# A change to a kernel

A Trainium2 kernel in Tile for eight cores. Each change is traced through the code before it is run; then its result is given, and at the end why.

## The inputs

From the reference program:

~~~python
D_MODEL = 2048
BATCH = 1
SEQ = 512
DEPTH = 1
CHUNK = 64
N_BRANCH = 4
BRANCH_W = D_MODEL // 4
GMLP_BLOCK = 128
GMLP_GROUPS = 4
GMLP_GW = BRANCH_W // GMLP_GROUPS
HEAD_DIM = 64
N_Q_HEADS = BRANCH_W // HEAD_DIM
N_KV_HEADS = 2
Q_PER_KV = N_Q_HEADS // N_KV_HEADS
WINDOW = 128
WIN_CHUNKS = WINDOW // CHUNK
POOL_WINDOWS = (2, 4, 8, 16)
POOL_GROUPS = 4
POOL_GW = BRANCH_W // POOL_GROUPS
POOL_OUT_GW = D_MODEL // POOL_GROUPS
CONV_W = 31
D_FF = -(-8 * D_MODEL // (3 * 256)) * 256
IN_A = 2 * BRANCH_W
IN_B_Q = N_Q_HEADS * HEAD_DIM
IN_B_KV = N_KV_HEADS * HEAD_DIM
IN_B = IN_B_Q + 2 * IN_B_KV
IN_C = BRANCH_W
IN_D = 2 * BRANCH_W
D_IN = IN_A + IN_B + IN_C + IN_D
NEG = float(np.finfo(np.float32).min)
kernel_name = "hybrid_gated_parallel_mixers_chunk_causal"
_drawn_inputs = setup_float32
def setup_float32(seed: int = 0) -> dict:
    key = jax.random.key(0)
    ks = jax.random.split(key, 32)
    L, D = DEPTH, D_MODEL
    def nrm(k, shape, scale):
        return jax.random.normal(k, shape, jnp.float32) * scale
    def gain(k, shape):
        return 1.0 + nrm(k, shape, 0.05)
    return {
        "x": nrm(ks[0], (BATCH, SEQ, D), 1.0),
        "norm_mix_pre": gain(ks[1], (L, D)),
        "norm_mix_post": gain(ks[2], (L, D)),
        "norm_ffn_pre": gain(ks[3], (L, D)),
        "norm_ffn_post": gain(ks[4], (L, D)),
        "w_in": nrm(ks[5], (L, D, D_IN), D ** -0.5),
        "a_vnorm_g": gain(ks[6], (L, BRANCH_W)),
        "a_vnorm_b": nrm(ks[7], (L, BRANCH_W), 0.02),
        "a_w_s": nrm(ks[8], (L, GMLP_GROUPS, GMLP_BLOCK, GMLP_BLOCK), GMLP_BLOCK ** -0.5),
        "a_b_s": gain(ks[9], (L, GMLP_GROUPS, GMLP_BLOCK)),
        "a_w_out": nrm(ks[10], (L, BRANCH_W, D), BRANCH_W ** -0.5),
        "b_sinks": nrm(ks[11], (L, N_Q_HEADS), 0.5),
        "b_w_out": nrm(ks[12], (L, BRANCH_W, D), BRANCH_W ** -0.5),
        "c_w_map": nrm(ks[13], (L, POOL_GROUPS, POOL_GW, POOL_OUT_GW), POOL_GW ** -0.5),
        "c_scale": gain(ks[14], (L, D)),
        "d_w_dw": nrm(ks[15], (L, CONV_W, BRANCH_W), CONV_W ** -0.5),
        "d_b_dw": nrm(ks[16], (L, BRANCH_W), 0.02),
        "d_ln_g": gain(ks[17], (L, BRANCH_W)),
        "d_ln_b": nrm(ks[18], (L, BRANCH_W), 0.02),
        "d_w_out": nrm(ks[19], (L, BRANCH_W, D), BRANCH_W ** -0.5),
        "w_gate": nrm(ks[20], (L, N_BRANCH, D, D), D ** -0.5),
        "b_gate": nrm(ks[21], (L, N_BRANCH, D), 0.02),
        "w_o": nrm(ks[22], (L, D, D), D ** -0.5),
        "w_ffn_in": nrm(ks[23], (L, D, 2 * D_FF), D ** -0.5),
        "w_ffn_out": nrm(ks[24], (L, D_FF, D), D_FF ** -0.5),
    }
def setup_float32(seed=0):
    import zlib
    import numpy as np
    out = dict(_drawn_inputs(seed))
    spreads = {}
    factors = {'a_vnorm_g': 3.343,
     'a_vnorm_b': 8.0,
     'a_b_s': 3.03,
     'b_sinks': 8.0,
     'd_b_dw': 3.766,
     'd_ln_g': 2.732,
     'd_ln_b': 8.0,
     'b_gate': 8.0}
    for name, (base, spread) in spreads.items():
        noise = np.random.default_rng([zlib.crc32(name.encode()), seed]).standard_normal(out[name].shape)
        drawn = base * np.exp(spread * noise) if base else spread * noise
        out[name] = __import__('jax').numpy.asarray(drawn.astype(out[name].dtype))
    for name, factor in factors.items():
        out[name] = (out[name] * factor).astype(out[name].dtype)
    return out
def setup_inputs():
    return {k: jnp.asarray(v).astype(jnp.bfloat16) for k, v in setup_float32(0).items()}
~~~

## The kernel

This version passes the check below.

~~~python
import ml_dtypes
import numpy as np
import concourse.bass as bass
from concourse import mybir
AX = ("core_a", "core_b", "hbm")
G = [list(range(8))]
BF = mybir.dt.bfloat16
F32 = mybir.dt.float32
ACT = mybir.ActivationFunctionType
ALU = mybir.AluOpType
X = mybir.AxisListType.X
D = 2048
KB = 1024
def input_shard_spec():
    last = (None, None, AX)
    return {
        "w_in": last, "w_gate": (None, None, None, AX), "b_gate": last,
        "a_w_out": last, "b_w_out": last, "d_w_out": last, "w_o": last, "w_ffn_out": last,
        "c_scale": (None, AX), "norm_mix_post": (None, AX),
        "norm_ffn_pre": (None, AX), "norm_ffn_post": (None, AX),
    }
def _tables():
    band = np.zeros((8, 128, 4, 64), np.float32)
    for pid in range(8):
        for g, w in enumerate((2, 4, 8, 16)):
            for t in range(64):
                T = pid * 64 + t
                cnt = min(T + 1, w)
                for s in range(T - cnt + 1, T + 1):
                    row = s - pid * 64 if s >= pid * 64 else 64 + s - (pid - 1) * 64
                    band[pid, row, g, t] += 1.0 / cnt
                band[pid, t, g, t] -= 1.0
    par = np.ones((8, 128, 1), np.float32)
    par[0::2, 64:] = 0.0
    mask = np.zeros((8, 1, 4, 64), np.float32)
    mask[0] = -1e30
    return band.astype(ml_dtypes.bfloat16), par, mask.astype(ml_dtypes.bfloat16)
def kernel(tc, ins, outs):
    nc = tc.nc
    out = outs[0]
    I = ins
    pid = nc.sync.partition_id()
    pid_pe = nc.tensor.partition_id()
    band_np, par_np, mask_np = _tables()
    band_d = nc.inline_tensor(band_np)
    par_d = nc.inline_tensor(par_np)
    mask_d = nc.inline_tensor(mask_np)
    id_d = nc.inline_tensor(np.eye(128, dtype=np.float32).astype(ml_dtypes.bfloat16))
    import contextlib
    with contextlib.ExitStack() as st:
        P = st.enter_context(tc.sbuf_pool(name="sb", bufs=1))
        PP = st.enter_context(tc.tile_pool(name="ps", bufs=1, space=bass.MemoryType.PSUM))
        st.enter_context(tc.manual_schedule())
        def T(name, shape, dt, off):
            return P.tile(shape, dt, name=name, tag=name, offset=off)
        class Arena:
            def __init__(self, lo, hi):
                self.o, self.hi = lo, hi
            def __call__(self, name, shape, dt):
                n = int(np.prod(shape[1:])) * (2 if dt == BF else 4)
                t = T(name, shape, dt, self.o)
                self.o += (n + 31) // 32 * 32
                assert self.o <= self.hi, (name, self.o, self.hi)
                return t
        def ps_mm():
            return PP.tile([128, 512], F32, name="mm", tag="mm", bufs=4)
        def ps_mx():
            return PP.tile([128, 512], F32, name="mx", tag="mx", bufs=2)
        def ps_tr32():
            return PP.tile([128, 512], F32, name="tr32", tag="tr", bufs=2)
        def ps_tr():
            return PP.tile([128, 1024], BF, name="tr", tag="tr", bufs=2)
        V, S_, PL, PE, SP = nc.vector, nc.scalar, nc.gpsimd, nc.tensor, nc.sync
        r0 = Arena(0, 45 * KB)
        xt = [r0(f"xt{i}", [128, D], BF) for i in range(2)]
        r0.o = 24 * KB
        w_in = r0("w_in", [128, 16, 416], BF)
        zh = r0("zh", [128, 8, 416], BF)
        hT = T("hT", [128, 16, 256], BF, 45 * KB)
        h1 = T("h1", [128, 2, 16, 128], BF, 53 * KB)
        hx = T("hx", [128, 2, 2, 128], BF, 102 * KB)
        vro = T("vro", [2, 128], BF, 103 * KB + 128)
        gow = T("gow", [128, 2], F32, 103 * KB + 384)
        sto = T("sto", [128, 2], F32, 103 * KB)
        sti = T("sti", [128, 8, 2], F32, 103 * KB + 64)
        wg = T("wg", [128, 4, 16, 256], BF, 61 * KB)
        sg = T("sg", [128, 4, 2, 512], BF, 94 * KB)
        mo1 = T("mo1", [128, 8, 64], BF, 102 * KB)
        mo2 = T("mo2", [128, 8, 64], BF, 103 * KB)
        sq = T("sq", [128, D], BF, 104 * KB)
        mT1 = T("mT1", [128, 8, 8, 64], BF, 104 * KB)
        mT2 = T("mT2", [128, 8, 8, 64], BF, 112 * KB)
        mx = Arena(120 * KB, 144 * KB)
        dg = [T(f"dg{i}", [128, 31, 128], BF, o) for i, o in enumerate((144 * KB, 152 * KB))]
        prod = {g: T(f"prod{g}", [128, 31, 64], F32, o) for g, o in ((2, 160 * KB + 512), (3, 178688))}
        acc = {g: T(f"acc{g}", [128, 64], F32, o) for g, o in ((2, 160 * KB + 8448), (3, 186624))}
        rest = Arena(160 * KB + 512, 191 * KB)
        wo = rest("wo", [128, 16, 256], BF)
        wp = rest("wp", [128, 3, 4, 256], BF)
        yg_off = rest.o
        assert yg_off == 178688, yg_off
        yg = rest("yg", [128, 4, 256], F32)
        x1 = rest("x1", [128, 4, 256], F32)
        wc = rest("wc", [128, 256], BF)
        csc = rest("csc", [128, 256], BF)
        xs = rest("xs", [128, 4, 256], BF)
        ident = rest("ident", [128, 128], BF)
        vr = rest("vr", [16, 128], BF)
        vr2 = rest("vr2", [64, 128], BF)
        vT = rest("vT", [128, 48], F32)
        gpo = rest("gpo", [128, 256], BF)
        gfo = rest("gfo", [128, 256], BF)
        half = rest("half", [128, 2], F32)
        eps = rest("eps", [128, 1], F32)
        mkr = rest("mkr", [1, 8], BF)
        fnc = rest("fnc", [1, 16], BF)
        fnf = rest("fnf", [1, 8], F32)
        dmy = rest("dmy", [1, 8], F32)
        sm = rest("sm", [128, 96], F32)
        onr = rest("onr", [1, 128], BF)
        wrm = T("wrm", [128, 512], BF, 111 * KB)
        zsb = T("zsb", [64, 9, 416], BF, 112 * KB)
        dq = [T(f"dq{i}", [128, 128], BF, 110 * KB + 256 * i) for i in range(4)]
        rb = T("rb", [128, 512], BF, 108 * KB)
        aw = mx("aw", [64, 4, 128], BF)
        band = mx("band", [128, 4, 64], BF)
        vg = mx("vg", [128, 512], BF)
        vb = mx("vb", [128, 512], BF)
        snk = mx("snk", [128, 4], BF)
        wdw = mx("wdw", [31, 512], BF)
        par = mx("par", [128, 1], F32)
        mrow = mx("mrow", [1, 256], BF)
        bsr = mx("bsr", [128, 4, 64], BF)
        wdT = mx("wdT", [128, 4, 31], BF)
        w2f = mx("w2f", [128, 15], F32)
        kv = mx("kv", [128, 4, 2, 64], BF)
        qb = mx("qb", [128, 4, 2, 64], BF)
        wsT = mx("wsT", [128, 4, 64], BF)
        smc = [0]
        def small(n, name):
            t = sm[:, smc[0]:smc[0] + n]
            smc[0] += n
            assert smc[0] <= 96
            return t
        def rsqrt(dst, src, n, scale, eps):
            V.tensor_scalar(dst, src, scale, eps, ALU.mult, ALU.add)
            PL.tensor_tensor(dst, dst, half[0:dst.shape[0], 0:n], ALU.pow)
        class Exchange:
            def __init__(self, *outs_, n):
                self.cm = tc.collective(replica_groups=G, shared_outs=list(outs_), sems=n)
                self.cc = self.cm.__enter__()
                self.n, self.i = n, 0
            def send(self, *pairs, pat="R p f -> S p R f", kw="repeat"):
                cc, inc, sem = self.cc, 0, self.cc.sems[self.i]
                self.i += 1
                for d, s_ in pairs:
                    inc += cc.remote_dma_broadcast_einops(d, s_, remote_sem=sem, **{kw: pat})
                cc.wait_inc(sem, inc, acquire=[d for d, _ in pairs])
                if self.i == self.n:
                    self.cm.__exit__(None, None, None)
        xin = I["x"]
        w_in_v = I["w_in"][0, :, :].rearrange("(k p) c -> p k c", p=128)
        def load_x(t, c=slice(0, D)):
            SP.dma_start(out=xt[t][:, c], in_=xin[0, t * 128:(t + 1) * 128, c])
        def load_xs(t):
            SP.dma_start(out=xs[:, t:t + 2, :],
                         in_=xin[0, t * 128:(t + 2) * 128, bass.ds(pid * 256, 256)].rearrange("(t p) c -> p t c", p=128))
        def load_win(q):
            SP.dma_start(out=w_in[:, 4 * q:4 * q + 4, :], in_=w_in_v[:, 4 * q:4 * q + 4, :])
        nc.scalar.dma_start(out=ident[:], in_=id_d[:, :])
        nc.scalar.dma_start(out=vr[0:16, :], in_=I["norm_mix_pre"][0, :].rearrange("(k p) -> k p", p=128))
        nc.scalar.dma_start(out=wdw[:], in_=I["d_w_dw"][0, :, :])
        V.memset(wrm[:], 1.0)
        V.memset(dmy[:], 0.0)
        S_.activation(dmy[:], dmy[:], ACT.Sqrt)
        V.memset(half[:], -0.5)
        V.memset(eps[:], 1e-6)
        V.memset(vr2[:], 0.0)
        V.memset(zsb[:, 0, :], 0.0)
        V.memset(onr[:], 1.0)
        PL.memset(qb[:], 0.0)
        exz = Exchange(h1[:], sti[:], zh[:], n=4)
        load_x(0, slice(0, 1024))
        load_x(0, slice(1024, 2048))
        load_win(0)
        load_x(1, slice(0, 1024))
        load_x(1, slice(1024, 2048))
        load_xs(2)
        SP.dma_start(out=vro[:], in_=I["norm_mix_pre"][0, bass.ds(pid * 256, 256)].rearrange("(k p) -> k p", p=128))
        load_win(1)
        load_win(2)
        load_win(3)
        p0 = (pid % 2) * 64
        def load_gate(b, q):
            SP.dma_start(out=wg[:, b, 8 * q:8 * q + 8, :],
                         in_=I["w_gate"][0, b, 1024 * q:1024 * q + 1024, :].rearrange("(k p) c -> p k c", p=128))
        tiny = [
            (vr2[18:26, :], I["b_gate"][0, :, :].rearrange("b (k p) -> (b k) p", p=128)),
            (vr2[16:18, :], I["norm_ffn_pre"][0, :].rearrange("(k p) -> k p", p=128)),
            (vr2[26:30, :], I["d_b_dw"][0, :].rearrange("(k p) -> k p", p=128)),
            (vr2[34:38, :], I["d_ln_g"][0, :].rearrange("(k p) -> k p", p=128)),
            (vr2[38:42, :], I["d_ln_b"][0, :].rearrange("(k p) -> k p", p=128)),
            (aw[:, :, 0:64], I["a_w_s"][0, :, bass.ds(p0, 64), bass.ds(p0, 64)].rearrange("g i j -> i g j")),
            (aw[:, :, 64:128], I["a_w_s"][0, :, bass.ds(p0, 64), 0:64].rearrange("g i j -> i g j")),
            (par[:], par_d[bass.ds(pid, 1), :, :].rearrange("o p c -> (o p) c")),
        ]
        for d, s_ in tiny:
            SP.dma_start(out=d, in_=s_)
        def fence(ap):
            SP.dma_start(out=fnc[0:1, 0:8], in_=ap)
        gT = vT[:, 0:16]
        r4 = small(4, "r4")
        ss4 = small(4, "ss4")
        def sqs(t):
            S_.activation(sq[:], xt[t][:], ACT.Square, accum_out=ss4[:, t:t + 1])
        def ms(t):
            V.tensor_scalar(ss4[:, t:t + 2], ss4[:, t:t + 2], 1.0 / D, 1e-6, ALU.mult, ALU.add)
            S_.activation(ss4[:, t:t + 2], ss4[:, t:t + 2], ACT.Sqrt)
        def rinv(t):
            V.reciprocal(r4[:, t:t + 2], ss4[:, t:t + 2])
            for u in range(t, t + 2):
                V.tensor_scalar(dq[u][:], ident[:], r4[:, u:u + 1], None, ALU.mult)
        def rbc(hf):
            rbp = ps_tr32()
            for t in range(2):
                PE.matmul(rbp[:, t * 128:t * 128 + 128], wrm[:, 0:128], dq[2 * hf + t][:], start=True, stop=True)
            V.tensor_copy(rb[:, hf * 256:hf * 256 + 256], rbp[:, 0:256])
        def hscale(k0, k1):
            hv = hT[:, k0:k1, :]
            V.tensor_tensor(hv, hv, rb[:, 0:256].unsqueeze(1).to_broadcast([128, k1 - k0, 256]), ALU.mult)
        def hscale1(t):
            hv = h1[:, t - 2, :, :]
            V.tensor_tensor(hv, hv, rb[:, t * 128:t * 128 + 128].unsqueeze(1).to_broadcast([128, 16, 128]), ALU.mult)
        def own():
            tr = ps_tr()
            PE.transpose(tr[0:128, 0:2], vro[0:2, :], ident[0:2, 0:2])
            V.tensor_copy(gow[:], tr[:, 0:2])
            tp = ps_tr32()
            for t in range(2):
                for kk in range(2):
                    o = (2 * t + kk) * 128
                    PE.matmul(tp[:, o:o + 128], xs[:, 2 + t, kk * 128:kk * 128 + 128], ident[:], start=True, stop=True)
            return tp
        def own_send(tp):
            for t in range(2):
                V.tensor_tensor(hx[:, t, :, :], tp[:, t * 256:t * 256 + 256].rearrange("p (k t) -> p k t", k=2),
                                gow[:].unsqueeze(2).to_broadcast([128, 2, 128]), ALU.mult)
                S_.activation(sq[:, 0:256], xs[:, 2 + t, :], ACT.Square, accum_out=sto[:, t:t + 1])
                exz.send((h1[:, t, :, :].rearrange("p (r k) t -> p r (k t)", k=2), hx[:, t, :, :].rearrange("p k t -> p (k t)")))
            exz.send((sti[:], sto[:]))
        def xpose(t, mid=None):
            for q in range(4):
                tp = ps_mm()
                for j in range(4):
                    k = q * 4 + j
                    PE.matmul(tp[:, j * 128:(j + 1) * 128], xt[t][:, k * 128:(k + 1) * 128],
                              ident[:], start=True, stop=True)
                if q == 0 and mid:
                    mid()
                V.tensor_tensor(hT[:, q * 4:q * 4 + 4, t * 128:(t + 1) * 128],
                                tp[:].rearrange("p (k t) -> p k t", k=4),
                                gT[:, q * 4:q * 4 + 4].unsqueeze(2).to_broadcast([128, 4, 128]), ALU.mult)
        zps = {}
        def zproj(t, ks=range(16)):
            if 0 in ks:
                zps[t] = ps_mx() if t < 2 else ps_mm()
            zp = zps[t]
            for k in ks:
                PE.matmul(zp[:, 0:416], hT[:, k, t * 128:(t + 1) * 128] if t < 2 else h1[:, t - 2, k, :], w_in[:, k, :], start=(k == 0), stop=(k == 15))
            if 15 in ks:
                zev(t, zp, 0, 416)
        def zev(t, zp, c0, c1):
            for h in range(2):
                S_.activation(zsb[:, 1 + h + 2 * t, c0:c1], zp[64 * h:64 * h + 64, 0:c1 - c0], ACT.Identity,
                              scale=r4[64 * h:64 * h + 64, t:t + 1])
        def zproj3():
            for c0 in (0, 224):
                zp = ps_mm()
                c1 = min(c0 + 224, 416)
                for k in range(16):
                    PE.matmul(zp[:, 0:c1 - c0], h1[:, 1, k, :], w_in[:, k, c0:c1], start=(k == 0), stop=(k == 15))
                zev(3, zp, c0, c1)
        def diag(g, eng, k0=0, k1=31):
            n = k1 - k0
            eng.tensor_tensor(dg[g][:, k0:k1, :], ident[:].unsqueeze(1).to_broadcast([128, n, 128]),
                              wdT[:, g, k0:k1].unsqueeze(2).to_broadcast([128, n, 128]), ALU.mult)
        wps = ps_mx()
        def warm(n):
            for _ in range(n):
                PE.matmul(wps[:], wrm[:, 0:128], wrm[:], start=True, stop=True)
        warm(6)
        def g_prep():
            tr = ps_tr()
            PE.transpose(tr[0:128, 0:16], vr[0:16, :], ident[0:16, 0:16])
            V.tensor_copy(gT, tr[:, 0:16])
        def conv_prep():
            tr = ps_tr()
            for g in range(4):
                PE.transpose(tr[:, g * 32:g * 32 + 31], wdw[:, g * 128:(g + 1) * 128], ident[0:31, 0:31])
            V.tensor_scalar(wdT[:], tr[:, 0:128].rearrange("p (g k) -> p g k", g=4)[:, :, 0:31], 0.5, None, ALU.mult)
            diag(0, PL)
        def vec_prep():
            tr = ps_tr()
            PE.transpose(tr[0:128, 0:64], vr2[0:64, :], ident[0:64, 0:64])
            V.tensor_copy(vT[:, 16:48], tr[:, 16:48])
            V.tensor_copy(w2f[:], wdT[:, 2, 16:31])
            V.tensor_scalar(vT[:, 18:26], vT[:, 18:26], 0.5, None, ALU.mult)
            tr = ps_tr()
            for g in range(4):
                PE.transpose(tr[:, g * 64:g * 64 + 64], aw[:, g, :], ident[0:64, 0:64])
            V.tensor_scalar(wsT[:], tr[:, 0:256].rearrange("p (g i) -> p g i", g=4), par[:, 0:1], None, ALU.mult)
        sqs(0)
        sqs(1)
        xpose(0, g_prep)
        conv_prep()
        zproj(0, range(4))
        warm(1)
        xpose(1)
        tp = own()
        zproj(1, range(4))
        zproj(0, range(4, 8))
        own_send(tp)
        SP.dma_start(out=fnf[0:1, 0:2], in_=sto[0:1, 0:2])
        for i in range(4):
            load_gate((0, 2)[i // 2], i % 2)
        load_xs(0)
        for d, s_ in (
            (mrow[:], mask_d[bass.ds(pid, 1), :, :, :].rearrange("o p g t -> (o p) (g t)")),
            (bsr[:], I["a_b_s"][0, :, bass.ds(p0, 64)].partition_broadcast(128)),
            (band[:], band_d[bass.ds(pid, 1), :, :, :].rearrange("o p g t -> (o p) g t")),
        ):
            SP.dma_start(out=d, in_=s_)
        SP.dma_start(out=wp[:, 0, :, :], in_=I["a_w_out"][0, :, :].rearrange("(k p) c -> p k c", p=128))
        diag(1, PL)
        ms(0)
        rinv(0)
        zproj(1, range(4, 8))
        zproj(0, range(8, 12))
        zproj(1, range(8, 12))
        zproj(0, range(12, 16))
        zproj(1, range(12, 16))
        rbc(0)
        V.tensor_reduce(ss4[:, 2:4], sti[:].rearrange("p r s -> p s r"), X, ALU.add)
        ms(2)
        hscale(0, 8)
        rinv(2)
        zproj(2)
        hscale(8, 16)
        zproj3()
        S_.activation(dmy[:], dmy[:], ACT.Gelu)
        exz.send((zh[0:64, :, :], zsb[:, 1:9, :]), (zh[64:128, :, :], zsb[:, 0:8, :]), pat="R P S F -> S P R F", kw="rearrange")
        def gate_gen():
            pend = []
            for hf in range(2):
                hs = slice(hf * 256, hf * 256 + 256)
                for b in (0, 2, 1, 3):
                    for ct in range(2):
                        ps = ps_mm()
                        for k in range(16):
                            PE.matmul(ps[:, 0:256], wg[:, b, k, ct * 128:(ct + 1) * 128],
                                      hT[:, k, :] if hf == 0 else h1[:, :, k, :], start=(k == 0), stop=(k == 15))
                            if k == 7 and pend:
                                pend.pop()()
                            if k < 15:
                                yield
                        def ev(ps=ps, b=b, ct=ct, hs=hs):
                            c = 18 + b * 2 + ct
                            S_.activation(sg[:, b, ct, hs], ps[:, 0:256], ACT.Tanh, scale=0.5, bias=vT[:, c:c + 1])
                        pend.append(ev)
                        yield
            while pend:
                pend.pop()()
        gg = gate_gen()
        filled = [0]
        def fill(n=10 ** 6):
            for _ in range(n):
                filled[0] += 1
                if next(gg, "end") == "end":
                    break
        fence(zh[0:1, 0, 0:8])
        SP.dma_start(out=vg[:], in_=I["a_vnorm_g"][0, :].partition_broadcast(128))
        SP.dma_start(out=vb[:], in_=I["a_vnorm_b"][0, :].partition_broadcast(128))
        for i in range(2):
            SP.dma_start(out=snk[64 * i:64 * i + 64, :],
                         in_=I["b_sinks"][0, :].rearrange("(p two) -> two p", two=2)[i, :].partition_broadcast(64))
        for i in range(2):
            load_gate(1, i)
        for i, nm in ((1, "b_w_out"), (2, "d_w_out")):
            SP.dma_start(out=wp[:, i, :, :], in_=I[nm][0, :, :].rearrange("(k p) c -> p k c", p=128))
        SP.dma_start(out=wc[:], in_=I["c_w_map"][0, bass.ds(pid // 2, 1), :, bass.ds((pid % 2) * 256, 256)].rearrange("o p c -> (o p) c"))
        SP.dma_start(out=csc[:], in_=I["c_scale"][0, :].partition_broadcast(128))
        for i in range(2):
            load_gate(3, i)
        wfa = [T(f"wfa{q}", [128, 4, 768], BF, q * 6 * KB) for q in range(4)]
        wfb = [T(f"wfb{q}", [128, 4, 640], BF, 24 * KB + q * 5 * KB) for q in range(4)]
        wf = I["w_ffn_in"]
        def load_cols(dst, q, c0, n, src):
            SP.dma_start(out=dst[q][:, :, c0:c0 + n],
                         in_=wf[0, 512 * q:512 * q + 512, bass.ds(pid * 704 + src, n)].rearrange("(k p) c -> p k c", p=128))
        def load_wfa(i):
            load_cols(wfa, i // 2, 384 * (i % 2), 384, 5632 * (i % 2))
        def load_wfb(q):
            load_cols(wfb, q, 0, 320, 384)
            load_cols(wfb, q, 320, 64, 5632 + 640)
            load_cols(wfb, q, 384, 256, 5632 + 384)
        z = zh[:].rearrange("p r c -> p (r c)")
        fill(8)
        rbc(1)
        vec_prep()
        hscale1(2)
        hscale1(3)
        fill(22)
        th = mx("th", [128, 512], BF)
        S_.activation(th[:], z[:, 2816:3328], ACT.Tanh, scale=0.5)
        ga = mx("ga", [128, 1024], BF)
        S_.activation(ga[:, 512:1024], z[:, 512:1024], ACT.Gelu)
        S_.activation(ga[0:64, 0:512], z[0:64, 0:512], ACT.Gelu)
        S_.activation(dmy[:], dmy[:], ACT.Exp)
        PL.tensor_copy(kv[:], z[:, 1536:1792].rearrange("p (a d) -> p a d", a=4).unsqueeze(2).to_broadcast([128, 4, 2, 64]))
        tr = ps_tr()
        for p in range(4):
            PE.transpose(tr[:, p * 64:p * 64 + 64], z[0:64, 1024 + p * 128:1152 + p * 128], ident[0:64, 0:64])
        for hh in range(2):
            V.tensor_copy(qb[64 * hh:64 * hh + 64, :, hh, :], tr[64 * hh:64 * hh + 64, 0:256].rearrange("p (g i) -> p g i", g=4))
        cp = ps_mx()
        for g in range(4):
            PE.matmul(cp[:, g * 64:g * 64 + 64], z[:, 1792 + g * 128:1920 + g * 128], band[:, g, :], start=True, stop=True)
        V.scalar_tensor_tensor(th[:], th[:], 1.0, z[:, 2304:2816], ALU.add, ALU.mult)
        fill(3)
        kT = mx("kT", [128, 2, 128], BF)
        tr = ps_tr()
        for v in range(2):
            PE.transpose(tr[:, v * 128:v * 128 + 128], kv[:, v, :, :].rearrange("p a d -> p (a d)"), ident[:])
        V.tensor_copy(kT[:], tr[:, 0:256].rearrange("p (v j) -> p v j", v=2))
        fill(6)
        tr = ps_tr()
        for g in range(4):
            PE.transpose(tr[:, g * 128:g * 128 + 128], th[:, g * 128:(g + 1) * 128], ident[:])
        yT = mx("yT", [128, 4, 128], BF)
        t4 = tr[:, 0:512].rearrange("p (g t) -> p g t", g=4)
        V.tensor_copy(yT[:, :, 0:64], t4[:, :, 64:128])
        V.tensor_copy(yT[:, :, 64:128], t4[:, :, 0:64])
        def taps(eng, g, a, b):
            w = yT[:, g, 34 + a:35 + a]
            w = bass.AP(w.tensor, w.offset, [w.ap[0], (1, b - a), (1, 64)])
            eng.tensor_tensor(prod[g][:, a:b, :], w, wdT[:, g, a:b].unsqueeze(2).to_broadcast([128, b - a, 64]), ALU.mult)
        def tap_sum(g, n):
            V.tensor_reduce(acc[g][:], prod[g][:, 0:n, :].rearrange("p k t -> p t k"), X, ALU.add)
            V.tensor_scalar(cvs[:, g, :], acc[g][:], vT[:, 26 + g:27 + g], None, ALU.add)
        taps(PL, 3, 16, 31)
        S_.copy(mo1[:, 4:8, :], cp[:, 0:256].rearrange("p (g t) -> p g t", g=4))
        for k in range(16, 31):
            S_.activation(prod[2][:, k, :], yT[:, 2, 34 + k:98 + k], ACT.Copy, scale=w2f[:, k - 16:k - 15])
        bst = mx("bst", [128, 6], F32)
        V.bn_stats(bst[:], ga[:, 512:1024])
        mv = mx("mv", [128, 2], F32)
        V.bn_aggr(mv[:], bst[:])
        rs = small(1, "rs")
        rsqrt(rs, mv[:, 1:2], 1, 1.0, 1e-5)
        taps(PL, 3, 0, 16)
        taps(PL, 2, 0, 16)
        fill(2)
        sc = ps_mx()
        for p in range(4):
            PE.matmul(sc[:, p * 128:(p + 1) * 128], qb[:, p, :, :].rearrange("p a d -> p (a d)"), kT[:, p // 2, :], start=(p == 0), stop=False)
        PE.matmul(sc[:].rearrange("p (a j) -> p a j", a=4)[:, :, 64:128], onr[:], mrow[:].rearrange("p (a j) -> p a j", a=4), start=False, stop=True)
        mxx = small(4, "mxx")
        V.tensor_reduce(mxx, sc[:].rearrange("p (a j) -> p a j", a=4), X, ALU.max)
        V.scalar_tensor_tensor(mxx, mxx, 0.125, snk[:], ALU.mult, ALU.max)
        nmx = small(4, "nmx")
        V.tensor_scalar(nmx, mxx, -1.0, None, ALU.mult)
        esk = small(4, "esk")
        V.tensor_tensor(esk, snk[:], nmx, ALU.add)
        sme = small(4, "sme")
        scs = mx("scs", [128, 4, 128], F32)
        for p in range(4):
            S_.activation(scs[:, p, :], sc[:, p * 128:(p + 1) * 128], ACT.Exp, scale=0.125, bias=nmx[:, p:p + 1], accum_out=sme[:, p:p + 1])
        S_.activation(esk, esk, ACT.Exp)
        cvs = mx("cvs", [128, 4, 64], BF)
        bsd = mx("bsd", [64, 6], F32)
        cvp = ps_mm()
        for g in range(2):
            o = g * 64
            for k in range(31):
                PE.matmul(cvp[:, o:o + 64], dg[g][:, k, :], yT[:, g, 34 + k:98 + k], start=(k == 0), stop=(k == 30))
        for g in range(2):
            S_.activation(cvs[:, g, :], cvp[:, g * 64:g * 64 + 64], ACT.Identity, bias=vT[:, 26 + g:27 + g])
        tr = ps_tr()
        for g in range(4):
            PE.transpose(tr[:, g * 64:g * 64 + 64], ga[0:64, g * 128:(g + 1) * 128], ident[0:64, 0:64])
        uT = mx("uT", [128, 256], BF)
        S_.copy(uT[:], tr[:, 0:256])
        mA = T("mA", [128, 8, 2, 512], BF, 144 * KB)
        exm = Exchange(mT1[:], mT2[:], mA[:], n=3)
        S_.activation(dmy[:], dmy[:], ACT.Silu)
        fill(4)
        vn = mx("vn", [128, 512], BF)
        V.tensor_scalar(vn[:], ga[:, 512:1024], mv[:, 0:1], rs, ALU.subtract, ALU.mult)
        V.tensor_tensor(vn[:], vn[:], vg[:], ALU.mult)
        V.tensor_tensor(vn[:], vn[:], vb[:], ALU.add)
        tap_sum(3, 31)
        V.tensor_tensor(sme, sme, esk, ALU.add)
        V.reciprocal(sme, sme)
        pb = mx("pb", [128, 4, 128], BF)
        V.tensor_tensor(pb[:], scs[:], sme.unsqueeze(2).to_broadcast([128, 4, 128]), ALU.mult)
        PL.tensor_tensor(prod[2][:, 0:15, :], prod[2][:, 0:15, :], prod[2][:, 16:31, :], ALU.add)
        fill(9)
        sv = ps_mx()
        for g in range(4):
            PE.matmul(sv[:, g * 64:g * 64 + 64], vn[:, g * 128:(g + 1) * 128], wsT[:, g, :], start=True, stop=True)
        fill(26)
        tr = ps_tr()
        for p in range(4):
            PE.transpose(tr[:, p * 128:p * 128 + 128], pb[:, p, :], ident[:])
        pT = mx("pT", [128, 4, 128], BF)
        S_.copy(pT[:], tr[:, 0:512].rearrange("p (a j) -> p a j", a=4))
        gmt = mx("gmt", [128, 256], F32)
        V.tensor_tensor(gmt[:], sv[:, 0:256], bsr[:].rearrange("p g i -> p (g i)"), ALU.add)
        V.tensor_tensor(mo1[:, 0:4, :].rearrange("p g i -> p (g i)"), gmt[:], uT[:], ALU.mult)
        exm.send((mT1[:].rearrange("p r b t -> p r (b t)"), mo1[:].rearrange("p b t -> p (b t)")))
        fill(7)
        op = ps_mx()
        for v in range(2):
            PE.matmul(op[:, v * 256:(v + 1) * 256], kv[:, 2 + v, :, :].rearrange("p a d -> p (a d)"),
                      pT[:, 2 * v:2 * v + 2, :].rearrange("p a j -> p (a j)"), start=True, stop=True)
        o4 = op[:].rearrange("p (a h q) -> p a h q", a=4, h=2)
        for hh in range(2):
            S_.copy(mo2[64 * hh:64 * hh + 64, 0:4, :], o4[64 * hh:64 * hh + 64, :, hh, :])
        tap_sum(2, 16)
        fill(6)
        trd = ps_tr()
        for g in range(4):
            PE.transpose(trd[0:64, g * 128:g * 128 + 128], cvs[:, g, :], ident[:])
        V.bn_stats(bsd[:], trd[0:64, 0:512])
        mvd = mx("mvd", [64, 2], F32)
        V.bn_aggr(mvd[:], bsd[:])
        rd = small(1, "rd")[0:64, :]
        rsqrt(rd, mvd[:, 1:2], 1, 1.0, 1e-5)
        V.tensor_tensor(wc[:], wc[:], csc[:], ALU.mult)
        yn = mx("yn", [64, 512], BF)
        V.tensor_scalar(yn[:], trd[0:64, 0:512], mvd[:, 0:1], rd, ALU.subtract, ALU.mult)
        fill(19)
        tr = ps_tr()
        for g in range(4):
            PE.transpose(tr[:, g * 64:g * 64 + 64], yn[:, g * 128:(g + 1) * 128], ident[0:64, 0:64])
        for g in range(4):
            S_.activation(mo2[:, 4 + g, :], tr[:, g * 64:g * 64 + 64], ACT.Silu, scale=vT[:, 34 + g:35 + g], bias=vT[:, 38 + g:39 + g])
        exm.send((mT2[:].rearrange("p r b t -> p r (b t)"), mo2[:].rearrange("p b t -> p (b t)")))
        fence(mo2[0:1, 7, 0:8])
        SP.dma_start(out=wo[:], in_=I["w_o"][0, :, :].rearrange("(k p) c -> p k c", p=128))
        SP.dma_start(out=gpo[:], in_=I["norm_mix_post"][0, :].partition_broadcast(128))
        SP.dma_start(out=gfo[:], in_=I["norm_ffn_post"][0, :].partition_broadcast(128))
        load_wfa(0)
        stt = [T(f"stt{i}", [128, 2, 4], F32, 142 * KB + 512 + 64 * i) for i in range(2)]
        fill(max(0, 124 - filled[0]))
        mo = T("mo", [128, 2, 512], BF, 102 * KB)
        gt = [T(f"gt{i}", [128, 4, 256], BF, 120 * KB + 2048 * i) for i in range(2)]
        scr = T("scr", [128, 2, 256], F32, 124 * KB)
        for t in range(4):
            V.scalar_tensor_tensor(scr[:, 0, :], xs[:, t, :], 1.0, xs[:, t, :], ALU.mult, ALU.mult, accum_out=stt[t // 2][:, t % 2, 3:4])
        cidx = pid_pe // 2
        def proj(hf):
            hs = slice(hf * 256, hf * 256 + 256)
            rs_ = slice(4 * hf, 4 * hf + 4)
            for pr in range(2):
                if pr == 1 and hf == 0:
                    fill(max(0, 144 - filled[0]))
                for ct in range(2):
                    cs = slice(ct * 128, ct * 128 + 128)
                    ps = ps_mm()
                    for i in range(2):
                        pv = ps[:, i * 256:i * 256 + 256]
                        if pr == 0 and i == 1:
                            PE.matmul(pv, wc[:, cs], mT1[:, rs_, bass.ds(cidx + 4, 1), :].rearrange("p r o t -> p r (o t)"), start=True, stop=True)
                        else:
                            mT_, base, wi = ((mT1, 0, 0), None, (mT2, 0, 1), (mT2, 4, 2))[pr * 2 + i]
                            for k in range(4):
                                PE.matmul(pv, wp[:, wi, k, cs], mT_[:, rs_, base + k, :], start=(k == 0), stop=(k == 3))
                    sgv = sg[:, :, ct, hs].rearrange("p (i two) c -> p two i c", two=2)[:, pr, :, :]
                    V.scalar_tensor_tensor(gt[ct][:, 2 * pr:2 * pr + 2, :], sgv, 1.0, ps[:].rearrange("p (i c) -> p i c", i=2), ALU.add, ALU.mult)
            for ct in range(2):
                V.tensor_tensor(gt[ct][:, 0:2, :], gt[ct][:, 0:2, :], gt[ct][:, 2:4, :], ALU.add)
                V.tensor_tensor(mo[:, ct, hs], gt[ct][:, 0, :], gt[ct][:, 1, :], ALU.add)
        def ag_m(hf):
            hs = slice(hf * 256, hf * 256 + 256)
            (exm, ex3 and ex3[0])[hf].send((mA[:, :, :, hs], mo[:, :, hs]), pat="R p c f -> S p R c f")
        ho = T("ho", [128, 2, 512], BF, 126 * KB)
        h2T = [T(f"h2T{i}", [128, 8, 2, 256], BF, (130 * KB, 104 * KB)[i]) for i in range(2)]
        sta = [T(f"sta{i}", [128, 8, 2, 4], F32, 142 * KB + 512 + 128 + 256 * i) for i in range(2)]
        h2 = T("h2", [128, 2, 256], BF, 128 * KB)
        ex3, ex4, ex5 = [], [], []
        def wo_mm(hf):
            stf, saf = stt[hf], sta[hf]
            for u in range(2):
                t = hf * 2 + u
                ps = ps_mm()
                pv = ps[:, 0:256]
                for k in range(16):
                    PE.matmul(pv, mA[:, k // 2, k % 2, t * 128:(t + 1) * 128], wo[:, k, :], start=(k == 0), stop=(k == 15))
                S_.activation(scr[:, 0, :], pv, ACT.Square, scale=0.5, accum_out=stf[:, u, 0:1])
                V.scalar_tensor_tensor(yg[:, t, :], pv, 0.5, gpo[:], ALU.mult, ALU.mult)
                V.scalar_tensor_tensor(scr[:, 1, :], yg[:, t, :], 1.0, xs[:, t, :], ALU.mult, ALU.mult, accum_out=stf[:, u, 1:2])
                S_.activation(scr[:, 0, :], yg[:, t, :], ACT.Square, accum_out=stf[:, u, 2:3])
            ex3[0].send((saf[:].rearrange("p r u s -> p r (u s)"), stf[:].rearrange("p u s -> p (u s)")))
        def h2_norm(hf):
            saf = sta[hf]
            tot = small(8, "tot")
            V.tensor_reduce(tot, saf[:].rearrange("p r u s -> p (u s) r"), X, ALU.add)
            t2 = tot.rearrange("p (u s) -> p u s", u=2)
            r1 = small(2, "r1")
            rsqrt(r1, t2[:, :, 0], 2, 1.0 / D, 1e-6)
            ssq = small(2, "ssq")
            V.tensor_tensor(ssq, t2[:, :, 2], r1, ALU.mult)
            V.scalar_tensor_tensor(ssq, t2[:, :, 1], 2.0, ssq, ALU.mult, ALU.add)
            V.tensor_tensor(ssq, ssq, r1, ALU.mult)
            V.tensor_tensor(ssq, ssq, t2[:, :, 3], ALU.add)
            V.tensor_scalar(ssq, ssq, 0.0, None, ALU.max)
            r2 = small(2, "r2")
            rsqrt(r2, ssq, 2, 1.0 / D, 1e-6)
            for u in range(2):
                t = hf * 2 + u
                V.scalar_tensor_tensor(x1[:, t, :], yg[:, t, :], r1[:, u:u + 1], xs[:, t, :], ALU.mult, ALU.add)
            for u in range(2):
                V.tensor_scalar(h2[:, u, :], x1[:, hf * 2 + u, :], r2[:, u:u + 1], None, ALU.mult)
        def h2_pose(hf):
            hs = slice(hf * 256, hf * 256 + 256)
            tr = ps_tr()
            for c in range(2):
                for u in range(2):
                    PE.transpose(tr[:, (c * 2 + u) * 128:(c * 2 + u + 1) * 128], h2[:, u, c * 128:(c + 1) * 128], ident[:])
            for c in range(2):
                V.tensor_scalar(ho[:, c, hs], tr[:, c * 256:c * 256 + 256], vT[:, 16 + c:17 + c], None, ALU.mult)
            (ex3, ex4)[hf][0].send((h2T[hf][:], ho[:, :, hs]), pat="R p c f -> S p R c f")
        aA = [T(f"aA{i}", [128, 8, 3, 256], BF, 45 * KB + i * 12 * KB) for i in range(2)]
        aB = [T(f"aB{i}", [128, 8, 2, 256], BF, 69 * KB + i * 8 * KB) for i in range(2)]
        aH = [T(f"aH{i}", [128, 9, 256], BF, 85 * KB + i * 4608) for i in range(2)]
        ao = [T(f"ao{i}", [128, 6, 256], BF, 94 * KB + 3072 * i) for i in range(2)]
        sl_ = [T(f"sil{i}", [128, 256], F32, 100 * KB + 1024 * i) for i in range(2)]
        def ffn_in(hf, js):
            def mm(w, c0):
                ps = ps_mm()
                for k in range(16):
                    PE.matmul(ps[:, 0:256], w[k // 4][:, k % 4, c0:c0 + 128], h2T[hf][:, k // 2, k % 2, :], start=(k == 0), stop=(k == 15))
                return ps
            for j in js:
                si = sl_[j % 2]
                if j < 5:
                    w, g0, u0 = (wfa, j * 128, 384 + j * 128) if j < 3 else (wfb, (j - 3) * 128, 384 + (j - 3) * 128)
                    pg = mm(w, g0)
                    S_.activation(si[:], pg[:, 0:256], ACT.Silu)
                    pu = mm(w, u0)
                    V.tensor_tensor(ao[hf][:, j, :], si[:], pu[:, 0:256], ALU.mult)
                else:
                    pg = mm(wfb, 256)
                    S_.activation(si[64:128, :], pg[0:64, 0:256], ACT.Silu)
                    V.tensor_tensor(ao[hf][64:128, 5, :], si[64:128, :], pg[64:128, 0:256], ALU.mult)
        def ag_a(hf):
            ex4[0].send((aA[hf][:].rearrange("p r c f -> p r (c f)"), ao[hf][:, 0:3, :].rearrange("p c f -> p (c f)")))
        def ag_b(hf):
            ex4[0].send((aH[hf][64:128, 0:8, :], ao[hf][64:128, 5, :]), (aH[hf][0:64, 1:9, :], ao[hf][64:128, 5, :]),
                      (aB[hf][:].rearrange("p r c f -> p r (c f)"), ao[hf][:, 3:5, :].rearrange("p c f -> p (c f)")))
        wfo = T("wfo", [128, 8, 5, 256], BF, 120 * KB)
        wfh = T("wfh", [128, 4, 256], BF, 142 * KB + 512)
        wfo_v = I["w_ffn_out"][0, :, :]
        def load_wfo(rs_):
            for rr in rs_:
                SP.dma_start(out=wfo[:, rr, :, :], in_=wfo_v[rr * 704:rr * 704 + 640, :].rearrange("(j p) c -> p j c", p=128))
        f_ = T("f_", [128, 4, 256], F32, 0)
        fo = T("fo", [128, 4, 256], BF, 4 * KB)
        og = T("og", [128, 4, 8, 256], BF, 6 * KB)
        st4 = T("st4", [128, 4, 8], F32, 22 * KB)
        sa4 = T("sa4", [128, 4, 8, 2], F32, 23 * KB)
        scf = T("scf", [128, 256], F32, 24 * KB)
        pvs = {}
        def ffn_out(t):
            hf, us = t // 2, slice((t % 2) * 128, (t % 2) * 128 + 128)
            pvs[t] = []
            for c0, c1 in (((0, 256),) if t < 3 else ((0, 128), (128, 256))):
                pv = ps_mm()[:, 0:c1 - c0]
                n = 0
                for j in range(3):
                    for rr in range(8):
                        PE.matmul(pv, aA[hf][:, rr, j, us], wfo[:, rr, j, c0:c1], start=(n == 0), stop=False)
                        n += 1
                for q in range(4):
                    PE.matmul(pv, aH[hf][:, 2 * q + 1, us], wfh[:, q, c0:c1], start=False, stop=False)
                for j in range(3, 5):
                    for rr in range(8):
                        PE.matmul(pv, aB[hf][:, rr, j - 3, us], wfo[:, rr, j, c0:c1], start=False, stop=(j == 4 and rr == 7))
                pvs[t].append((pv, c0, c1))
        def ffn_ev(t):
            n = len(pvs[t])
            for i, (pv, c0, c1) in enumerate(pvs[t]):
                S_.activation(scf[:, c0:c1], pv, ACT.Square, accum_out=st4[:, t, i:i + 1])
                V.tensor_tensor(f_[:, t, c0:c1], pv, gfo[:, c0:c1], ALU.mult)
            ex5[0].send((sa4[:, t, :, 0:n], st4[:, t, 0:n]))
        def fin(t):
            ts = slice(t * 128, (t + 1) * 128)
            q3 = small(1, "q3")
            if t < 3:
                V.tensor_reduce(q3, sa4[:, t, :, 0], X, ALU.add)
            else:
                V.tensor_reduce(q3, sa4[:, t, :, :].rearrange("p r s -> p (r s)"), X, ALU.add)
            r3 = small(1, "r3")
            if t < 3:
                rsqrt(r3, q3, 1, 1.0 / D, 1e-6)
            else:
                S_.activation(q3, q3, ACT.Sqrt, scale=1.0 / D, bias=eps[:, 0:1])
                V.reciprocal(r3, q3)
            for e, c0, c1 in ((V, 0, 256),):
                e.scalar_tensor_tensor(fo[:, t, c0:c1], f_[:, t, c0:c1], r3, x1[:, t, c0:c1], ALU.mult, ALU.add)
            if t < 3:
                ex5[0].send((og[:, t, :, :], fo[:, t, :]))
                step = 128 if t < 2 else 16
                for p in range(0, 128, step):
                    SP.dma_start(out=out[0, t * 128 + p:t * 128 + p + step, :].rearrange("p (r c) -> p r c", r=8),
                                 in_=og[p:p + step, t, :, :])
                return
            for p in range(0, 128, 32):
                ex5[0].send((og[p:p + 32, t, :, :], fo[p:p + 32, t, :]))
                SP.dma_start(out=out[0, t * 128 + p:t * 128 + p + 32, :].rearrange("p (r c) -> p r c", r=8),
                             in_=og[p:p + 32, t, :, :])
        proj(0)
        ag_m(0)
        ex3.append(Exchange(mA[:, :, :, 256:512], sta[0][:], h2T[0][:], sta[1][:], n=4))
        PL.memset(mkr[:], 0.0)
        fence(mkr[:])
        for i in range(1, 5):
            load_wfa(i)
        fill(45)
        wo_mm(0)
        SP.dma_start(out=fnf[0:1, 0:4], in_=sta[0][0:1, 0, 0, :])
        for i in range(5, 8):
            load_wfa(i)
        fill(24)
        h2_norm(0)
        fill(26)
        h2_pose(0)
        fence(h2T[0][0:1, 0, 0, 0:8])
        load_wfb(0)
        load_wfb(1)
        fill()
        proj(1)
        ag_m(1)
        fence(mA[0:1, 0, 0, 256:264])
        load_wfb(2)
        load_wfb(3)
        ffn_in(0, (0, 1))
        wo_mm(1)
        ex4.append(Exchange(h2T[1][:], aA[0][:], aH[0][:], aB[0][:], aA[1][:], aH[1][:], aB[1][:], n=5))
        h2_norm(1)
        load_wfo(range(8))
        for q in range(2):
            SP.dma_start(out=wfh[64 * q:64 * q + 64, :, :],
                         in_=wfo_v.rearrange("(r two x) c -> two x r c", two=2, x=704)[q, 640:704, :, :])
        ffn_in(0, (2, 5))
        h2_pose(1)
        ag_a(0)
        ffn_in(0, (3, 4))
        ag_b(0)
        ffn_in(1, (0, 1, 2))
        ag_a(1)
        ffn_in(1, (5, 3, 4))
        ag_b(1)
        ex5.append(Exchange(sa4[:], og[:], n=11))
        ffn_out(0)
        ffn_ev(0)
        for t in range(1, 4):
            if t == 3:
                S_.activation(dmy[:], dmy[:], ACT.Sqrt)
            ffn_out(t)
            fin(t - 1)
            ffn_ev(t)
        fin(3)
~~~

## The check

Each version is built for the chip and then run in the instruction-level simulator with its race detector on. The run must end, and the outputs must be finite and agree with the reference within bounds. A version can fail by a data race, a semaphore race, a deadlock, NaN or inf, wrong values, a read of memory that it has not written, or a refusal by the build. The simulator fills memory that was never written with NaN and refuses most reads of bytes that still belong to an earlier tile. Tile gives a tile its slot at its first write; tiles of one tag take their slots in the order in which the code first writes them, while other ready work may be reordered; a deadlock over slots is found when the kernel is built.

## Change 1, to the kernel above

~~~diff
--- before.py
+++ after.py
@@ -121,7 +121,7 @@
         wrm = T("wrm", [128, 512], BF, 111 * KB)
         zsb = T("zsb", [64, 9, 416], BF, 112 * KB)
         dq = [T(f"dq{i}", [128, 128], BF, 110 * KB + 256 * i) for i in range(4)]
-        rb = T("rb", [128, 512], BF, 108 * KB)
+        rb = T("rb", [128, 512], BF, 8 * KB)
         aw = mx("aw", [64, 4, 128], BF)
         band = mx("band", [128, 4, 64], BF)
         vg = mx("vg", [128, 512], BF)
@@ -406,10 +406,9 @@
         z = zh[:].rearrange("p r c -> p (r c)")
         fill(8)
         rbc(1)
+        fill(5)
         vec_prep()
-        hscale1(2)
-        hscale1(3)
-        fill(22)
+        fill(14)
         th = mx("th", [128, 512], BF)
         S_.activation(th[:], z[:, 2816:3328], ACT.Tanh, scale=0.5)
         ga = mx("ga", [128, 1024], BF)
@@ -417,29 +416,29 @@
         S_.activation(ga[0:64, 0:512], z[0:64, 0:512], ACT.Gelu)
         S_.activation(dmy[:], dmy[:], ACT.Exp)
         PL.tensor_copy(kv[:], z[:, 1536:1792].rearrange("p (a d) -> p a d", a=4).unsqueeze(2).to_broadcast([128, 4, 2, 64]))
-        tr = ps_tr()
+        trq = ps_tr()
         for p in range(4):
-            PE.transpose(tr[:, p * 64:p * 64 + 64], z[0:64, 1024 + p * 128:1152 + p * 128], ident[0:64, 0:64])
-        for hh in range(2):
-            V.tensor_copy(qb[64 * hh:64 * hh + 64, :, hh, :], tr[64 * hh:64 * hh + 64, 0:256].rearrange("p (g i) -> p g i", g=4))
+            PE.transpose(trq[:, p * 64:p * 64 + 64], z[0:64, 1024 + p * 128:1152 + p * 128], ident[0:64, 0:64])
         cp = ps_mx()
         for g in range(4):
             PE.matmul(cp[:, g * 64:g * 64 + 64], z[:, 1792 + g * 128:1920 + g * 128], band[:, g, :], start=True, stop=True)
         V.scalar_tensor_tensor(th[:], th[:], 1.0, z[:, 2304:2816], ALU.add, ALU.mult)
-        fill(3)
+        fill(8)
+        tr = ps_tr()
+        for g in range(4):
+            PE.transpose(tr[:, g * 128:g * 128 + 128], th[:, g * 128:(g + 1) * 128], ident[:])
+        yT = mx("yT", [128, 4, 128], BF)
+        t4 = tr[:, 0:512].rearrange("p (g t) -> p g t", g=4)
+        for hh in range(2):
+            V.tensor_copy(qb[64 * hh:64 * hh + 64, :, hh, :], trq[64 * hh:64 * hh + 64, 0:256].rearrange("p (g i) -> p g i", g=4))
+        V.tensor_copy(yT[:, :, 0:64], t4[:, :, 64:128])
+        V.tensor_copy(yT[:, :, 64:128], t4[:, :, 0:64])
+        fill(2)
         kT = mx("kT", [128, 2, 128], BF)
         tr = ps_tr()
         for v in range(2):
             PE.transpose(tr[:, v * 128:v * 128 + 128], kv[:, v, :, :].rearrange("p a d -> p (a d)"), ident[:])
         V.tensor_copy(kT[:], tr[:, 0:256].rearrange("p (v j) -> p v j", v=2))
-        fill(6)
-        tr = ps_tr()
-        for g in range(4):
-            PE.transpose(tr[:, g * 128:g * 128 + 128], th[:, g * 128:(g + 1) * 128], ident[:])
-        yT = mx("yT", [128, 4, 128], BF)
-        t4 = tr[:, 0:512].rearrange("p (g t) -> p g t", g=4)
-        V.tensor_copy(yT[:, :, 0:64], t4[:, :, 64:128])
-        V.tensor_copy(yT[:, :, 64:128], t4[:, :, 0:64])
         def taps(eng, g, a, b):
             w = yT[:, g, 34 + a:35 + a]
             w = bass.AP(w.tensor, w.offset, [w.ap[0], (1, b - a), (1, 64)])
@@ -459,7 +458,7 @@
         rsqrt(rs, mv[:, 1:2], 1, 1.0, 1e-5)
         taps(PL, 3, 0, 16)
         taps(PL, 2, 0, 16)
-        fill(2)
+        fill(4)
         sc = ps_mx()
         for p in range(4):
             PE.matmul(sc[:, p * 128:(p + 1) * 128], qb[:, p, :, :].rearrange("p a d -> p (a d)"), kT[:, p // 2, :], start=(p == 0), stop=False)
@@ -504,11 +503,11 @@
         pb = mx("pb", [128, 4, 128], BF)
         V.tensor_tensor(pb[:], scs[:], sme.unsqueeze(2).to_broadcast([128, 4, 128]), ALU.mult)
         PL.tensor_tensor(prod[2][:, 0:15, :], prod[2][:, 0:15, :], prod[2][:, 16:31, :], ALU.add)
-        fill(9)
+        fill(2)
         sv = ps_mx()
         for g in range(4):
             PE.matmul(sv[:, g * 64:g * 64 + 64], vn[:, g * 128:(g + 1) * 128], wsT[:, g, :], start=True, stop=True)
-        fill(26)
+        fill(28)
         tr = ps_tr()
         for p in range(4):
             PE.transpose(tr[:, p * 128:p * 128 + 128], pb[:, p, :], ident[:])
@@ -539,6 +538,8 @@
         V.tensor_tensor(wc[:], wc[:], csc[:], ALU.mult)
         yn = mx("yn", [64, 512], BF)
         V.tensor_scalar(yn[:], trd[0:64, 0:512], mvd[:, 0:1], rd, ALU.subtract, ALU.mult)
+        hscale1(2)
+        hscale1(3)
         fill(19)
         tr = ps_tr()
         for g in range(4):
~~~

### Trace

1. Hunks in order.
   - `rb` (1024 B per partition) moves from 108 KB to 8 KB.
   - After `rbc(1)`: `fill(5)` is added before `vec_prep()`, both `hscale1` calls leave, and `fill(22)` becomes `fill(14)`.
   - The q transposes go into `trq` (tag `tr`), and the qb copies move below the th transposes. The th/yT block moves above the kT block, so the arena order of yT (1024 B) and kT (512 B) swaps.
   - Fills become 8 and 2 there. Later, `fill(2)` becomes 4, 9 becomes 2 and 26 becomes 28.
   - `hscale1(2)` and `hscale1(3)` (reads of rb, read-write of h1) land after yn and before `fill(19)`.

2. Who else holds 8192..9216? `xt` takes 0..4 KB and 4..8 KB, then `r0.o = 24 * KB` puts w_in at 24 KB. Tiles created there later are `wfa[1]` (6..12 KB) and `og` (6..22 KB). `rbc(0)` is the first write of rb, and nothing earlier claimed the range.

3. Is rb overwritten before its last read, now late? `load_wfa(i)` uses `wfa[i // 2]`. The early `load_wfa(0)` writes `wfa[0]`, 0..6 KB, below rb. `wfa[1]` is first written by `load_wfa(2)`, in `for i in range(1, 5)` after `proj(0)` and the fence on mkr. hscale1(3) precedes that in the code. The new overlap is a local SP DMA over a tile last read by VectorE. Both are tiles known to the framework, whose tracking of accesses and releases makes the DMA wait on that read. `og` comes later still.

4. Why the old address would not do: mT1 spans 104..112 KB and peers write it after `exm` opens, while hscale1 now runs after `exm.send` of mT1. With rb at 8 KB no read falls inside mT1. The other tenants of that range (sq, dq, wrm) have their last uses at `own_send`, `rbc(1)` and `rbc(1)`, all before `exm`. `rbc(1)` still writes columns 256..511, and hscale1(2) and (3) read 256..383 and 384..511. No write to rb lies between.

5. Do the gates read h1 before it is scaled? In `gate_gen`, hf 0 reads hT and hf 1 reads `h1[:, :, k, :]`. One group costs 16 `next` calls (15 yields for k<15, one at the end), and 8 groups make 128, so h1 is first read at call 129. New counts: 8, 13, 27, 35, 37, 41, 45 (after exm), 47, 75, 82, 88. hscale1 stands at 88. `fill(19)` gives 107, then `fill(max(0, 124 - filled[0]))` gives 124, and 129 falls inside `proj(0)`. The scale is traced 41 calls ahead, and PE's read depends on it.

6. Does scaling late harm another h1 reader? zproj(2) and zproj3 need h1 unscaled, with `zev` applying r4. They are traced before the z exchange, and hscale1 still follows them. The writers of h1 were exz sends; exz has n=4 (two h1, sti, zh) and closed at the zh send. The next tile over 53..61 KB is `aA[0]` (45..57 KB) or `aA[1]`, both owned by ex4, opened much later.

7. Is vT ready for the first Tanh? `ev` is appended in call 16 and popped at k=7 of the next group, call 24. `vec_prep` now stands after call 13, so `vT[:, 18:26]` is written and halved 11 calls earlier. wsT, w2f and the d_ln entries are used further on.

8. Tag `tr` with two buffers: allocations run rbc(1), vec_prep (two), trq, th tr, kT tr. Both trq and th tr are live together, which exactly fills two slots. Does anything block? trq needs the slot of vec_prep's first tr, read by the vT copies. th tr needs the slot of the aw transposes, read by the wsT op. Both readers are already queued on V. Next on V: the th product, the qb copies (waiting only on trq transposes), then the yT copies. On PE, the kT transposes wait for the qb copies, which precede in V's FIFO and need nothing later from PE. No cycle is present.

9. Name binding: `t4` is a view made from the th `tr` before `tr` is rebound for kT, and both yT copies come before the rebind. The qb copies read `trq`, all 256 columns of which the four transposes wrote, at matching partition halves. qb's other half was zeroed by `PL.memset`. `sc` reads qb and kT, both written above it; `taps` reads yT, also above. PSUM to SBUF copies on VectorE are legal.

10. Arena swap: yT and kT are multiples of 32 bytes and adjacent in allocation order, so the sum and every later offset stay equal. Tiles laid over the arena afterwards (gt, scr, ho, h2T) are still written only after their reads.

11. Tag `mm`, four slots: at call 41 group 3 (calls 33..48) is open and group 2's Tanh ran at call 40. `cvp` takes the next slot. Group 4 begins at call 49 in group 1's slot, freed by call 24's Tanh; group 5 at 65 needs group 2's. cvp's readers are traced at once. From 124 on the sequence is the old one: group 8, two proj tiles, group 9, with group 8's Tanh at 136.

12. Tag `mx`: cp, sc, sv, op keep their order. cp's only reader, the `S_.copy` to mo1, comes before sc, hence before sv reuses that bank.

13. V carries hscale1 between yn and the qualifying Silu work. Its inputs are long complete, so V only spends time. PE's yn transposes wait on yn, which is ahead of it. No semaphore count in any Exchange changes, and exz, exm and ex3 keep their n.

14. Weighing: no step left a fault open. The riskiest new access is hscale1's late read of rb at 8 KB, beneath `wfa[1]` and after exm opened. It closes because only `load_wfa(2)`, after `proj(0)`, first touches those bytes, and h1 is not consumed until call 129. The forecast is that the check passes.

Verdict before the run: it passes the check (chance of passing: 93 in 100).

### Result

The version passed the check.

## Why change 1 passed

A near version deadlocked:

~~~text
concourse.bass_interp.DeadlockException: Deadlock detected!
Tile mT1_126 (needed by I-648, InstRemoteDMABroadcastHostgenTriggerAnt from kernel.py::151) is waiting for a slot of tag 'mT1' (without tag= or offset=, a tile's tag is its name) of pool 'sb' (bufs=1); live tiles on the bytes of that tag's free slots: rb_161.
If tiles on the same bytes must be live at the same time, give one of them other bytes, for example with offset= or a larger ring window.
Core 0, ins I-649, InstRegisterAlu from kernel.py::151 deadlocked waiting for instruction I-648, InstRemoteDMABroadcastHostgenTriggerAnt from kernel.py::151 to start in instruction I-649
[cut]
~~~

From that version to this one:

~~~diff
--- before.py
+++ after.py
@@ -122,5 +122,5 @@
         zsb = T("zsb", [64, 9, 416], BF, 112 * KB)
         dq = [T(f"dq{i}", [128, 128], BF, 110 * KB + 256 * i) for i in range(4)]
-        rb = T("rb", [128, 512], BF, 108 * KB)
+        rb = T("rb", [128, 512], BF, 8 * KB)
         aw = mx("aw", [64, 4, 128], BF)
         band = mx("band", [128, 4, 64], BF)
@@ -409,5 +409,5 @@
         fill(5)
         vec_prep()
-        fill(11)
+        fill(14)
         th = mx("th", [128, 512], BF)
         S_.activation(th[:], z[:, 2816:3328], ACT.Tanh, scale=0.5)
@@ -417,12 +417,12 @@
         S_.activation(dmy[:], dmy[:], ACT.Exp)
         PL.tensor_copy(kv[:], z[:, 1536:1792].rearrange("p (a d) -> p a d", a=4).unsqueeze(2).to_broadcast([128, 4, 2, 64]))
-        tr = ps_tr()
+        trq = ps_tr()
         for p in range(4):
-            PE.transpose(tr[:, p * 64:p * 64 + 64], z[0:64, 1024 + p * 128:1152 + p * 128], ident[0:64, 0:64])
+            PE.transpose(trq[:, p * 64:p * 64 + 64], z[0:64, 1024 + p * 128:1152 + p * 128], ident[0:64, 0:64])
         cp = ps_mx()
         for g in range(4):
             PE.matmul(cp[:, g * 64:g * 64 + 64], z[:, 1792 + g * 128:1920 + g * 128], band[:, g, :], start=True, stop=True)
         V.scalar_tensor_tensor(th[:], th[:], 1.0, z[:, 2304:2816], ALU.add, ALU.mult)
-        fill(7)
+        fill(8)
         tr = ps_tr()
         for g in range(4):
@@ -431,5 +431,5 @@
         t4 = tr[:, 0:512].rearrange("p (g t) -> p g t", g=4)
         for hh in range(2):
-            V.tensor_copy(qb[64 * hh:64 * hh + 64, :, hh, :], tr[64 * hh:64 * hh + 64, 0:256].rearrange("p (g i) -> p g i", g=4))
+            V.tensor_copy(qb[64 * hh:64 * hh + 64, :, hh, :], trq[64 * hh:64 * hh + 64, 0:256].rearrange("p (g i) -> p g i", g=4))
         V.tensor_copy(yT[:, :, 0:64], t4[:, :, 64:128])
         V.tensor_copy(yT[:, :, 64:128], t4[:, :, 0:64])
~~~

The weak place is the late pair `hscale1(2)`, `hscale1(3)`. They read `rb` after `exm.send((mT1[:]...` has been traced. In the near version `rb` was `T("rb", [128, 512], BF, 108 * KB)`, which is 108 to 109 KB, inside `mT1` (8 × 8 × 64 bf16 = 8192 bytes, 104 to 112 KB).

The rule comes from the message: a tile cannot take its slot while another tile on the same bytes is live. Tile mT1_126, needed by the broadcast I-648, waits, and the live tile on its bytes is rb_161. `rb` is released only by the reads that stand later in `hscale1(3)`. Those sit on VectorE behind `yn`, which needs `rd` from a Pool `pow` traced after the send. That this closes the circle through the issuing queue is likely; the message names only I-649 waiting for I-648.

Of the lines that differ, the fill counts and `trq` do not touch this overlap; `trq` mends a separate fault that the deadlock hid, since the near version's qb copies read the rebound `tr` with the th transposes. The line that prevents it is `rb = T("rb", [128, 512], BF, 8 * KB)`. It takes 8192 to 9216, above both `xt` tiles, which end at 8 KB. The next tile on those bytes is `wfa[1]` (6 to 12 KB), first written by `load_wfa(2)` after `proj(0)`. By then both multiplies are traced, so Tile makes that DMA wait on reads whose completion needs nothing from it.

In the original kernel `rb` at 108 KB was safe because both `hscale1` calls ran before `exm` opened.

The trace in hindsight. Step 4 decided it: with the late `hscale1`, the old address lay under `mT1`; step 3 closed the new address against `wfa[1]`. The recounts hold: 88 calls traced at `hscale1`, h1 first read at call 129, and the `tr` slots as step 8 states. Step 4 described the danger as peers writing while `rb` is read; the run showed the same overlap stopping earlier, as a wait for the slot. The pass settles for the simulator the doubts of steps 8 and 11 over slots. On a chip the version is not run.

To carry over. When reads of a tile at a fixed offset are moved later past the opening write of another tile, check which tiles share its bytes at the new place: an overlap makes that write wait for a release standing behind it.
